# A change to a kernel

A Trainium2 kernel in raw Bass. Each change is traced through the code before it is run; then its result is given, and at the end why.

## The inputs

From the reference program:

~~~python
D_MODEL = 2048
BATCH = 1
SEQ = 256
DEPTH = 1
CHUNK = 64
D_HGRN = D_MODEL // 2
HGRN_HEAD_DIM = 128
HGRN_HEADS = D_HGRN // HGRN_HEAD_DIM
D_POOL = D_MODEL - D_HGRN
POOL_WINDOWS = (2, 4, 8, 16)
N_POOL_GROUPS = len(POOL_WINDOWS)
POOL_GROUP_DIM = D_POOL // N_POOL_GROUPS
D_IN = 4 * D_HGRN + D_POOL
D_FF = 5632
RMS_EPS = 1e-6
kernel_name = "hymba_style_hgrn2_pool_macaron_block"
_drawn_inputs = setup_inputs
def setup_inputs(seed: int = 0) -> dict:
    key = jax.random.key(seed)
    ks = jax.random.split(key, 20)
    n = jax.random.normal
    def gain(k, d):
        return 1.0 + 0.02 * n(k, (DEPTH, d), jnp.float32)
    return {
        "x": n(ks[0], (BATCH, SEQ, D_MODEL), jnp.float32),
        "ffn1_pre_g": gain(ks[1], D_MODEL),
        "ffn1_w_gate": n(ks[2], (DEPTH, D_MODEL, D_FF), jnp.float32) * D_MODEL ** -0.5,
        "ffn1_w_up": n(ks[3], (DEPTH, D_MODEL, D_FF), jnp.float32) * D_MODEL ** -0.5,
        "ffn1_w_down": n(ks[4], (DEPTH, D_FF, D_MODEL), jnp.float32) * D_FF ** -0.5,
        "ffn1_post_g": gain(ks[5], D_MODEL),
        "mix_pre_g": gain(ks[6], D_MODEL),
        "w_in": n(ks[7], (DEPTH, D_MODEL, D_IN), jnp.float32) * D_MODEL ** -0.5,
        "hgrn_lb_logits": n(ks[8], (DEPTH + 1, D_HGRN), jnp.float32),
        "hgrn_g_norm": gain(ks[9], HGRN_HEAD_DIM),
        "w_pool": n(ks[10], (DEPTH, N_POOL_GROUPS, POOL_GROUP_DIM, POOL_GROUP_DIM), jnp.float32) * POOL_GROUP_DIM ** -0.5,
        "pool_scale": gain(ks[11], D_POOL),
        "w_out": n(ks[12], (DEPTH, D_MODEL, D_MODEL), jnp.float32) * D_MODEL ** -0.5,
        "mix_post_g": gain(ks[13], D_MODEL),
        "ffn2_pre_g": gain(ks[14], D_MODEL),
        "ffn2_w_gate": n(ks[15], (DEPTH, D_MODEL, D_FF), jnp.float32) * D_MODEL ** -0.5,
        "ffn2_w_up": n(ks[16], (DEPTH, D_MODEL, D_FF), jnp.float32) * D_MODEL ** -0.5,
        "ffn2_w_down": n(ks[17], (DEPTH, D_FF, D_MODEL), jnp.float32) * D_FF ** -0.5,
        "ffn2_post_g": gain(ks[18], D_MODEL),
    }
def setup_inputs(seed=0):
    import zlib
    import numpy as np
    out = dict(_drawn_inputs(seed))
    spreads = {}
    factors = {'ffn1_pre_g': 3.28,
     'ffn1_post_g': 4.731,
     'hgrn_g_norm': 24.148,
     'pool_scale': 18.369,
     'mix_post_g': 10.977,
     'ffn2_pre_g': 18.521,
     'ffn2_post_g': 35.168}
    for name, (base, spread) in spreads.items():
        noise = np.random.default_rng([zlib.crc32(name.encode()), seed]).standard_normal(out[name].shape)
        drawn = base * np.exp(spread * noise) if base else spread * noise
        out[name] = __import__('jax').numpy.asarray(drawn.astype(out[name].dtype))
    for name, factor in factors.items():
        out[name] = (out[name] * factor).astype(out[name].dtype)
    return out
~~~

## The kernel

This version passes the check below. Parts that the changes do not touch are left out, as marked.

~~~python
import concourse.bass as bass
from concourse import mybir
from concourse.alu_op_type import AluOpType as ALU
from contextlib import ExitStack
P = 128
SEQ, D, FF = 256, 2048, 5632
TOK = SEQ // P
KC = D // P
FC = FF // P
NT = 512
FTILES = FF // NT
DN = D // NT
DH = D // 2
HEADS = DH // P
INTILES = 5 * DH // NT
WINDOWS = (2, 4, 8, 16)
WMAX = max(WINDOWS)
EPS = 1e-6
LEVELS = (1, 2, 4, 8, 16, 32, 64)
RING = 8
AHEAD = 5
SPLIT = 4
UNITS = {1: ((0, 0), (0, 1), (1, 0), (1, 1), (0, 2), (1, 2), (0, 3), (1, 3)),
         2: ((0, 0), (1, 0), (0, 1), (1, 1), (0, 2), (1, 2), (0, 3), (1, 3))}
XCOLS = ((0, 256), (256, 512), (512, 1024), (1024, 1536), (1536, 2048))
NS = 6
PLAIN = KC // 2 - NS
UP = 16 + 2 * PLAIN * (FTILES - 1)
NQ = NS * (FTILES - 1)
U1 = 0
D1 = U1 + UP
IN = D1 + 2 * FC
OUT = IN + 8 * INTILES
U2 = OUT + 2 * KC
D2 = U2 + UP
END = D2 + 2 * FC
RING_ORDER = (6, 5, 2, 3, 7, 0, 1, 4)
def slot(g):
    for b, d in ((U1, D1), (U2, D2)):
        if b + 16 <= g < d:
            return (g - b) % 2
        if b + RING <= g < b + 16:
            return (2, 3, 0, 1, 4, 2, 0, 1)[g - b - RING]
        if b <= g < b + RING:
            return RING_ORDER[g - b]
    return RING_ORDER[(g - (D2 if g >= D2 else D1)) % RING]
LOADS, FREED = [], []
for _g in range(END):
    _same = [i for i in range(_g) if slot(i) == slot(_g)]
    LOADS.append(len(_same) + 1)
    FREED.append(_same[-1] + 1 if _same else 0)
def area(q):
    return (q + 1) % 3
T2, T4, T3, T1, B22, B11, B21 = range(7)
G_FFN1, G_MIX, G_FFN2, LB0, LB1, PSC = 0, 16, 32, 48, 56, 64
VROWS = 72
VEARLY = G_MIX
TB = (4, 5, 6)
JUNK = 7
def build(nc, x_d, g1pre_d, w1g_d, w1u_d, w1d_d, g1post_d, mixpre_d, win_d, lb_d, gnorm_d,
          wpool_d, psc_d, wout_d, mixpost_d, g2pre_d, w2g_d, w2u_d, w2d_d, g2post_d, out_d):
# ... lines 62 to 64 left out
    ACT = mybir.ActivationFunctionType
    AX = mybir.AxisListType
    K = 1024
    base = (nc.sbuf_base + 63) // 64 * 64
    def at(name, kib, shape, dt=f32):
        return nc.alloc_sbuf_tensor_at(name, shape, dt, offset=base + int(kib * K))
    raw = at("raw", 0, [P, RING, 1024])
    wlo = at("wlo", 0, [P, RING, 1024], f32r)
    whi = at("whi", 32, [P, RING, 1024], f32r)
# ... lines 74 to 83 left out
    U = [at(f"U{n}", kib, [P, NT]) for n, kib in enumerate((144, 146, 30, 62))]
# ... lines 85 to 91 left out
    h_d = [nc.dram_tensor(f"gated{f}", (FTILES, P, TOK * NT), f32, kind="Internal").ap() for f in range(2)]
# ... lines 93 to 111 left out
    T = at("T", 64, [P, HEADS, SEQ])
# ... lines 113 to 121 left out
    S = at("S", 124, [P, HEADS, 3 * P])
# ... lines 123 to 125 left out
    with ExitStack() as ctx:
        ps = [ctx.enter_context(nc.psum_tensor(f"ps{i}", [P, NT], f32)) for i in range(8)]
        def sem(name):
            return ctx.enter_context(nc.semaphore(name))
        raw_in = [sem(f"raw_in{i}") for i in range(RING)]
        s_in = [sem("s_in_0"), sem("s_in_1")]
        s_t, s_bhi, s_blo, s_thi, s_tlo = (sem(n) for n in ("s_t", "s_bhi", "s_blo", "s_thi", "s_tlo"))
        sf_ok, sfhi_ok, sprep_ok = sem("sf_ok"), sem("sfhi_ok"), sem("sprep_ok")
        p_done, p1_ok, post_ok = sem("p_done"), sem("p1_ok"), sem("post_ok")
        h_st = [sem("h_st_0"), sem("h_st_1")]
        h_in = [sem("h_in_first"), sem("h_in_odd"), sem("h_in_even")]
        hi_ready, lo_ready = sem("hi_ready"), sem("lo_ready")
        w_used = sem("w_used")
        x_in = [sem(f"x_in{i}") for i in range(len(XCOLS))]
        vec_in, vrest_in, gain_in, mixw_in = sem("vec_in"), sem("vrest_in"), sem("gain_in"), sem("mixw_in")
        ident_ok, consts_ok = sem("ident_ok"), sem("consts_ok")
        vcol_tr, vcol_ok = sem("vcol_tr"), sem("vcol_ok")
        silu_ok, h_ok = sem("silu_ok"), sem("h_ok")
        h_tr, h_hi, h_lo = sem("h_tr"), sem("h_hi"), sem("h_lo")
        y_done, y_free, y_sq = sem("y_done"), sem("y_free"), sem("y_sq")
        ms_ok, r_ok = sem("ms_ok"), sem("r_ok")
        xn_ok, x_sq = sem("xn_ok"), sem("x_sq")
        x_tr, x_hi, x_lo = sem("x_tr"), sem("x_hi"), sem("x_lo")
        u_tr, u_hi, u_lo = sem("u_tr"), sem("u_hi"), sem("u_lo")
        dv, gp = sem("dv"), sem("gp")
        nat_ok, in_tr, in_ev, fk_ok = sem("nat_ok"), sem("in_tr"), sem("in_ev"), sem("fk_ok")
        lb_in, lb_exp = sem("lb_in"), sem("lb_exp")
        lev_ready, lev_done, s_last = sem("lev_ready"), sem("lev_done"), sem("s_last")
        o_done, o_sq, hms_ok, hr_ok, orn_ok = (sem(n) for n in ("o_done", "o_sq", "hms_ok", "hr_ok", "orn_ok"))
        pool_mm, pool_ev, wp_mm, yp_hi, yp_lo = (sem(n) for n in ("pool_mm", "pool_ev", "wp_mm", "yp_hi", "yp_lo"))
        yrec_ok, yr_tr, yr_hi, yr_lo = (sem(n) for n in ("yrec_ok", "yr_tr", "yr_hi", "yr_lo"))
# ... lines 157 to 162 left out
        def flat(ap):
            return ap.rearrange("p a b -> p (a b)")
        def block_sum(ap, part):
            return ap[:, part].rearrange("p a b c -> p (a b c)")
        def stored(f, u):
            return 16 * ((6, 5)[u % 2] * f + u // 2 + 1)
        def back(u):
            return 0 if u == 0 else 2 - u % 2
        def landed(f, u):
            return 16 * (f + 1 if u == 0 else 5 * f + (u + 1) // 2)
        @block.sync
        def _(sp):
            def load(g, src):
                if FREED[g]:
                    sp.wait_ge(w_used, FREED[g])
                dst = raw[:, slot(g), :]
                if src.shape[1] == 2:
                    dst = dst.rearrange("p (c f) -> p c f", c=2)
                sp.dma_start(dst, src).then_inc(raw_in[slot(g)], 16)
            def up(b, w):
                f = 0 if b == U1 else 1
                rows = [m[0].rearrange("(c p) f -> p c f", p=P) for m in w]
                def part(m, pair, j):
                    return rows[m][:, 2 * pair:2 * pair + 2, j * NT:(j + 1) * NT]
                def plain(j, i):
                    for m in range(2):
                        load(b + 16 + 2 * PLAIN * (j - 1) + 2 * i + m, part(m, NS + i, j))
                def sums(j, s):
                    q = NS * (j - 1) + s
                    dst = stg[q % 2]
                    if q >= 2:
                        sp.wait_ge(s_t, NQ * f + q - 1)
                        sp.wait_ge(s_blo, NQ * f + q - 1)
                    else:
                        sp.wait_ge(w_used, b + 5)
                    sp.dma_start(dst[:, 0:2, :], part(1, s, j)).then_inc(s_in[q % 2], 16)
                    sp.dma_start(dst[:, 2:4, :], part(0, s, j)).then_inc(s_in[q % 2], 16)
# ... lines 200 to 220 left out
            def store_h(f, u):
                sp.wait_ge(h_ok, 2 * (FTILES * f + u + 1))
                sp.dma_start(h_d[f][u], flat(gated_h[u % 2][:])).then_inc(h_st[u % 2], 16)
            def load_h(f, u):
                sp.wait_ge(h_st[u % 2], stored(f, u))
                if u >= 3:
                    sp.wait_ge(h_tr, 2 * (FTILES * f + u - 1))
                sp.dma_start(flat(h_back[back(u)][:]), h_d[f][u]).then_inc(h_in[back(u)], 16)
# ... lines 229 to 252 left out
            def load_x(n):
                cols = slice(*XCOLS[n])
                sp.dma_start(x[:, :, cols], xv[:, :, cols]).then_inc(x_in[n], 16)
# ... lines 256 to 273 left out
        def _(pool):
            count = [0]
            def link(ins):
                count[0] += 1
                ins.then_inc(gp, 1)
                pool.wait_ge(gp, count[0])
            link(nc.gpsimd.memset(ident[:], 0.0))
            nc.gpsimd.affine_select(out=ident[:], in_=ident[:], compare_op=ALU.not_equal, fill=1.0, base=0,
                                    pattern=[[-1, P]], channel_multiplier=1).then_inc(ident_ok, 1)
            link(nc.gpsimd.memset(mhalf[:], -0.5))
            def inv_root(n, k, t0=0, t1=TOK):
                pool.wait_ge(ms_ok, n)
                nc.gpsimd.tensor_tensor(rr[:, k, t0:t1], ms[:, k, t0:t1], mhalf[:, t0:t1], ALU.pow).then_inc(r_ok, 1)
            def load_gain(b, gain):
                pool.wait_ge(w_used, b)
                pool.dma_start(gpost[:], gain[0:1, :].broadcast_to([P, D])).then_inc(gain_in, 16)
            def token_sums(f, part):
                if f:
                    pool.wait_ge(u_lo, (23, 28)[part])
                else:
                    pool.wait_ge(x_lo, 3 * part + 3)
                k0 = 6 * part
                if part:
                    pool.wait_ge(gp, count[0])
                link(nc.gpsimd.tensor_tensor(xf[:].rearrange("p n c t -> p (n c) t"), xT_hi[:, k0:k0 + 6, :].bitcast(f32),
                                             xT_lo[:, k0:k0 + 6, :].bitcast(f32), ALU.add))
                a11, a12, a21, a22 = (xf[:, :, c, t * P:(t + 1) * P] for t in range(TOK) for c in range(2))
                link(nc.gpsimd.tensor_tensor(Sf[:, part, 0], a21, a22, ALU.add))
                link(nc.gpsimd.tensor_tensor(Sf[:, part, 1], Sf[:, part, 0], a11, ALU.subtract))
                nc.gpsimd.tensor_tensor(Sf[:, part, 2], a21, a11, ALU.subtract)
                link(nc.gpsimd.tensor_tensor(Sf[:, part, 3], a12, Sf[:, part, 1], ALU.subtract))
                nc.gpsimd.sem_inc(sf_ok, 1)
            def weight_sums(f, q):
                w, r = sraw[area(q)], stg[q % 2]
                pool.wait_ge(s_in[q % 2], 32 * (NQ // 2 * f + q // 2 + 1))
                if q >= 3:
                    pool.wait_ge(p_done, 7 * (NQ * f + q - 2))
                elif q == 1:
                    pool.wait_ge(w_used, (U2 if f else U1) + 14)
                link(nc.gpsimd.tensor_tensor(w[:, T3:T1 + 1, :], r[:, 0:1, :].broadcast_to([P, 2, NT]),
                                             r[:, 1:3, :], ALU.subtract))
                link(nc.gpsimd.tensor_tensor(w[:, T2, :], r[:, 1, :], w[:, T1, :], ALU.subtract))
                nc.gpsimd.tensor_tensor(w[:, T4, :], r[:, 3, :], w[:, T2, :], ALU.subtract).then_inc(s_t, 1)
            token_sums(0, 0)
            token_sums(0, 1)
            weight_sums(0, 0)
            inv_root(1, 0)
            for q in range(1, NQ):
                weight_sums(0, q)
            load_gain(D1, g1post_d)
            inv_root(2, 1, 0, 1)
            inv_root(3, 1, 1, 2)
            pool.wait_ge(w_used, IN)
            pool.dma_start(gn_sb[:], gnorm_d[0:1, :].broadcast_to([P, P])).then_inc(mixw_in, 16)
            pool.dma_start(wp_sb[:], wpool_d[0].rearrange("g (c p) d -> p (g c) d", p=P)).then_inc(mixw_in, 16)
            inv_root(4, 2)
            for wi, w in enumerate(WINDOWS):
                link(nc.gpsimd.memset(band[:, wi, :], 1.0 / w))
                for t in range(w - 1):
                    link(nc.gpsimd.memset(band[:, wi, t:t + 1], 1.0 / (t + 1)))
                for c0, n in ((0, SEQ), (SEQ, P)):
                    b = band[:, wi, c0:c0 + n]
                    link(nc.gpsimd.affine_select(out=b, in_=b, compare_op=ALU.is_ge, fill=0.0, base=0,
                                                 pattern=[[1, n]], channel_multiplier=-1))
                    link(nc.gpsimd.affine_select(out=b, in_=b, compare_op=ALU.is_ge, fill=0.0, base=w - 1,
                                                 pattern=[[-1, n]], channel_multiplier=1))
                    link(nc.gpsimd.tensor_tensor(b[:, 0:P], b[:, 0:P], ident[:], ALU.subtract))
            for li, m in enumerate(LEVELS):
                link(nc.gpsimd.memset(mask[:, li, :], 1.0))
                n = P // (2 * m)
                for blk in range(2):
                    v = mask[:, li, 64 * blk:64 * blk + 64].rearrange("p (j m) -> p j m", m=m)
                    link(nc.gpsimd.affine_select(out=v, in_=v, compare_op=ALU.is_ge, fill=0.0, base=0,
                                                 pattern=[[-2 * m, n], [0, m]], channel_multiplier=1))
                    ins = nc.gpsimd.affine_select(out=v, in_=v, compare_op=ALU.is_ge, fill=0.0, base=m - 1,
                                                  pattern=[[2 * m, n], [0, m]], channel_multiplier=-1)
                    if li < len(LEVELS) - 1 or blk == 0:
                        link(ins)
            ins.then_inc(consts_ok, 1)
            pool.wait_ge(hms_ok, 1)
            nc.gpsimd.tensor_tensor(flat(hrr[:]), flat(hms[:]), mhalf[:], ALU.pow).then_inc(hr_ok, 1)
            load_gain(OUT, mixpost_d)
            inv_root(5, 3, 0, 1)
            inv_root(6, 3, 1, 2)
            token_sums(1, 0)
            token_sums(1, 1)
            weight_sums(1, 0)
            inv_root(7, 4)
            for q in range(1, NQ):
                weight_sums(1, q)
            load_gain(D2, g2post_d)
            inv_root(8, 5, 0, 1)
            inv_root(9, 5, 1, 2)
        @block.scalar
        def _(act):
            def hi(g):
                if g >= END:
                    return
                act.wait_ge(raw_in[slot(g)], 16 * LOADS[g])
                nc.scalar.activation(whi[:, slot(g), :], raw[:, slot(g), :], ACT.Copy).then_inc(hi_ready, 1)
            def plain_hi(b, j, i):
                for m in range(2):
                    hi(b + 16 + 2 * PLAIN * (j - 1) + 2 * i + m)
            def block_hi(f, j, s):
                q = NS * (j - 1) + s
                act.wait_ge(s_in[q % 2], 32 * (NQ // 2 * f + q // 2 + 1))
                if q >= 3:
                    act.wait_ge(p_done, 7 * (NQ * f + q - 2))
                elif q == 1:
                    act.wait_ge(w_used, (U2 if f else U1) + 14)
                nc.scalar.activation(flat(shi[area(q)][:, B22:B21 + 1, :]), flat(stg[q % 2][:, 1:4, :]),
                                     ACT.Copy).then_inc(s_bhi, 1)
            def sum_hi(f, j, s):
                q = NS * (j - 1) + s
                act.wait_ge(s_t, NQ * f + q + 1)
                nc.scalar.activation(flat(shi[area(q)][:, T2:T1 + 1, :]), flat(sraw[area(q)][:, T2:T1 + 1, :]),
                                     ACT.Copy).then_inc(s_thi, 1)
            def token_sums_hi(f, part):
                act.wait_ge(sf_ok, 2 * f + part + 1)
                nc.scalar.activation(block_sum(S_hi, part), block_sum(Sf, part), ACT.Copy).then_inc(sfhi_ok, 1)
            squares = {x_sq: 0, y_sq: 0}
            before = []
            def square(dst, src, signal):
                if before:
                    act.wait_ge(*before[-1])
                squares[signal] += 1
                before.append((signal, squares[signal]))
                nc.scalar.activation(ps[JUNK][:], src, ACT.Square, accum_out=dst).then_inc(signal, 1)
            def x_hi_part(step, g0, s):
                act.wait_ge(x_tr, 8 * step + s + 1)
                for c in range(2):
                    k = 2 * s + c
                    ins = nc.scalar.activation(xT_hi[:, k, :], ps[TB[s % 3]][:, c * SEQ:(c + 1) * SEQ],
                                               ACT.Copy, scale=vcol[:, g0 + k:g0 + k + 1])
                ins.then_inc(x_hi, 1)
            def x_square(n):
                for t in range(TOK):
                    square(ss[:, 0, t, n:n + 1], x[:, t, n * NT:(n + 1) * NT], x_sq)
            def unit_square(k, step, u):
                t, n = UNITS[step][u]
                act.wait_ge(xn_ok, 8 * (step - 1) + u + 1)
                square(ss[:, k, t, n:n + 1], x[:, t, n * NT:(n + 1) * NT], x_sq)
            def unit_hi(step, g0, u):
                t, n = UNITS[step][u]
                act.wait_ge(u_tr, 8 * (step - 1) + u + 1)
                act.wait_ge(xn_ok, 8 * (step - 1) + {0: 3 - step, 4: 6, 6: 8}.get(u, u + 1))
                for c in range(4):
                    k = 4 * n + c
                    ins = nc.scalar.activation(xT_hi[:, k, t * P:(t + 1) * P], ps[TB[u % 3]][:, c * P:(c + 1) * P],
                                               ACT.Copy, scale=vcol[:, g0 + k:g0 + k + 1])
                ins.then_inc(u_hi, 1)
            def hidden_hi(f, u):
                if u == 0:
                    act.wait_ge(p_done, 7 * NQ * (f + 1))
                    act.wait_ge(post_ok, 8 * (FTILES - 1) * (f + 1))
                for c in range(2):
                    act.wait_ge(h_tr, 2 * (FTILES * f + u) + 1 + c)
                    nc.scalar.activation(flat(hT_hi[:, 4 * u + 2 * c:4 * u + 2 * c + 2, :]), ps[4 + c][:],
                                         ACT.Copy).then_inc(h_hi, 1)
            def silu(b, j):
                f, k = (0, 0) if b == U1 else (1, 4)
                act.wait_ge(w_used, b + 16 + 2 * PLAIN * j - 1)
                if j == 0:
                    act.wait_ge(r_ok, 7 if f else 1)
                if j >= 2:
                    act.wait_ge(h_st[j % 2], stored(f, j - 2))
                for t in range(TOK):
                    nc.scalar.activation(gated_h[j % 2][:, t, :], ps[t][:], ACT.Silu,
                                         scale=rr[:, k, t:t + 1]).then_inc(silu_ok, 1)
# ... lines 443 to 469 left out
            def up_tile(b, j):
# ... lines 471 to 486 left out
                else:
                    block_hi(f, j + 1, 0)
                act.wait_ge(p_done, 7 * (NQ * f + NS * j - 1) + 1)
                act.wait_ge(post_ok, 8 * pp)
                nc.scalar.activation(U[0][:], ps[4][:], ACT.Copy).then_inc(p1_ok, 1)
                if last:
# ... lines 493 to 504 left out
            def up(b):
                first_tile(b)
                for j in range(1, FTILES):
                    up_tile(b, j)
            def y_square(k, i, t, n):
                square(ss[:, k, t, 2 * i + n:2 * i + n + 1], ps[2 * n + t][:], y_sq)
            def pair_middle(k, d, b):
                act.wait_ge(y_done, 4 * d + 1)
                y_square(k, 0, 0, 0)
                y_square(k, 0, 1, 0)
                act.wait_ge(w_used, b)
                y_square(k, 0, 0, 1)
                y_square(k, 0, 1, 1)
                hi(b + AHEAD - 1)
            def pair_last(k, d, b, between):
                hi(b + 1)
                for t in range(TOK):
                    for n in range(2):
                        if t and n:
                            act.wait_ge(w_used, b)
                        else:
                            act.wait_ge(y_done, 4 * d + 2 + 2 * t + n)
                        y_square(k, 1, t, n)
                        between(t, n)
            def to_mixer(k, b, g0):
                def between(t, n):
                    if (t, n) == (0, 1):
                        hi(b + 2)
                    if (t, n) == (1, 0):
                        unit_hi(1, g0, 0)
                        hi(b + 3)
# ... lines 536 to 557 left out
                def between(t, n):
                    if (t, n) == (0, 1):
                        hi(b + 2)
                    if (t, n) == (1, 0):
                        unit_hi(2, g0, 0)
                        hi(b + 3)
# ... lines 564 to 580 left out
            def down(b, d, k):
                for i in range(2):
                    for h in range(FC - 1 if i == 0 else FC - SPLIT):
                        hi(b + FC * i + h + AHEAD)
                        if i == 0 and h % 4 == 2 and h // 4 + 1 < FTILES:
                            hidden_hi(0 if b == D1 else 1, h // 4 + 1)
                    if i == 0:
                        pair_middle(k, d, b + FC)
# ... lines 589 to 598 left out
            for p in range(SPLIT, 8 * INTILES):
# ... lines 600 to 634 left out
                if h == 7:
                    act.wait_ge(w_used, IN + 8 * t + 8)
                    if t == 0:
                        act.wait_ge(r_ok, 4)
# ... lines 639 to 662 left out
        def _(dve):
            count = [0]
            V = nc.vector
            def link(ins):
                count[0] += 1
                ins.then_inc(dv, 1)
                dve.wait_ge(dv, count[0])
            def lo(g):
                if g >= END:
                    return
                dve.wait_ge(hi_ready, g + 1)
                V.tensor_tensor(wlo[:, slot(g), :], raw[:, slot(g), :],
                                whi[:, slot(g), :].bitcast(f32), ALU.subtract).then_inc(lo_ready, 1)
            def plain_lo(b, j, i):
                for m in range(2):
                    lo(b + 16 + 2 * PLAIN * (j - 1) + 2 * i + m)
            def block_lo(f, j, s):
                q = NS * (j - 1) + s
                dve.wait_ge(s_bhi, NQ * f + q + 1)
                V.tensor_tensor(flat(slo[area(q)][:, B22:B21 + 1, :]), flat(stg[q % 2][:, 1:4, :]),
                                flat(shi[area(q)][:, B22:B21 + 1, :]).bitcast(f32), ALU.subtract).then_inc(s_blo, 1)
            def sum_lo(f, j, s):
                q = NS * (j - 1) + s
                dve.wait_ge(s_thi, NQ * f + q + 1)
                V.tensor_tensor(flat(slo[area(q)][:, T2:T1 + 1, :]), flat(sraw[area(q)][:, T2:T1 + 1, :]),
                                flat(shi[area(q)][:, T2:T1 + 1, :]).bitcast(f32), ALU.subtract).then_inc(s_tlo, 1)
            def token_sums_lo(f, part):
                dve.wait_ge(sfhi_ok, 2 * f + part + 1)
                V.tensor_tensor(block_sum(S_lo, part), block_sum(Sf, part), block_sum(S_hi, part).bitcast(f32),
                                ALU.subtract).then_inc(sprep_ok, 1)
            def x_lo_part(step, g0, s):
                dve.wait_ge(x_hi, 8 * step + s + 1)
                for c in range(2):
                    k = 2 * s + c
                    ins = V.scalar_tensor_tensor(out=xT_lo[:, k, :], in0=ps[TB[s % 3]][:, c * SEQ:(c + 1) * SEQ],
                                                 scalar=vcol[:, g0 + k:g0 + k + 1], in1=xT_hi[:, k, :].bitcast(f32),
                                                 op0=ALU.mult, op1=ALU.subtract)
                ins.then_inc(x_lo, 1)
            def unit_lo(step, g0, u):
                t, n = UNITS[step][u]
                dve.wait_ge(u_hi, 8 * (step - 1) + u + 1)
                for c in range(4):
                    k = 4 * n + c
                    ins = V.scalar_tensor_tensor(out=xT_lo[:, k, t * P:(t + 1) * P], in0=ps[TB[u % 3]][:, c * P:(c + 1) * P],
                                                 scalar=vcol[:, g0 + k:g0 + k + 1],
                                                 in1=xT_hi[:, k, t * P:(t + 1) * P].bitcast(f32),
                                                 op0=ALU.mult, op1=ALU.subtract)
                    if c % 2:
                        ins.then_inc(u_lo, 1)
            def mean_square(k, signal, n, t0=0, t1=TOK, over=1.0):
                dve.wait_ge(signal, n)
                link(V.tensor_reduce(out=ms[:, k, t0:t1], in_=ss[:, k, t0:t1, :], op=ALU.add, axis=AX.X))
                V.tensor_scalar(ms[:, k, t0:t1], ms[:, k, t0:t1], over / D, over * EPS,
                                ALU.mult, ALU.add).then_inc(ms_ok, 1)
            def hidden_lo(f, u):
                for c in range(2):
                    dve.wait_ge(h_hi, 2 * (FTILES * f + u) + 1 + c)
                    V.tensor_tensor(flat(hT_lo[:, 4 * u + 2 * c:4 * u + 2 * c + 2, :]), ps[4 + c][:],
                                    flat(hT_hi[:, 4 * u + 2 * c:4 * u + 2 * c + 2, :]).bitcast(f32),
                                    ALU.subtract).then_inc(h_lo, 1)
            def gated(b, j):
                f, k = (0, 0) if b == U1 else (1, 4)
                dve.wait_ge(w_used, b + 16 + 2 * PLAIN * j)
                for t in range(TOK):
                    dve.wait_ge(silu_ok, 2 * (FTILES * f + j) + t + 1)
                    h = gated_h[j % 2][:, t, :]
                    V.scalar_tensor_tensor(out=h, in0=ps[2 + t][:], scalar=rr[:, k, t:t + 1], in1=h, op0=ALU.mult, op1=ALU.mult).then_inc(h_ok, 1)
            def combine(f, j):
                pp = (FTILES - 1) * f + j - 1
                def add(out, a, b, products, after=None):
                    dve.wait_ge(p_done, 7 * (NQ * f + NS * j - 1) + products)
                    if after is not None:
                        dve.wait_ge(post_ok, 8 * pp + after)
                    V.tensor_tensor(out[:], a[:], b[:], ALU.add).then_inc(post_ok, 1)
                dve.wait_ge(p1_ok, pp + 1)
                add(U[1], ps[6], U[0], 2)
                add(ps[0], ps[0], U[0], 3)
# ... lines 740 to 770 left out
            def up_tile(b, j):
                f = 0 if b == U1 else 1
                last = j == FTILES - 1
                if j > 1:
                    gated(b, j - 1)
                block_lo(f, j, 2)
                sum_lo(f, j, 2)
                block_lo(f, j, 3)
                plain_lo(b, j, 0)
                block_lo(f, j, 4)
                sum_lo(f, j, 3)
                block_lo(f, j, 5)
                sum_lo(f, j, 4)
                sum_lo(f, j, 5)
                lo(b + 16 + 2 * PLAIN * j - 2)
                if not last:
                    block_lo(f, j + 1, 0)
                lo(b + 16 + 2 * PLAIN * j - 1)
                if last:
                    lo(b + UP)
                combine(f, j)
                if last:
                    lo(b + UP + 1)
                    hidden_lo(f, 0)
                    gated(b, j)
                    lo(b + UP + 2)
                    lo(b + UP + 3)
                    lo(b + UP + 4)
                else:
                    sum_lo(f, j + 1, 0)
                    block_lo(f, j + 1, 1)
                    sum_lo(f, j + 1, 1)
            def up(b):
                first_tile(b)
                for j in range(1, FTILES):
                    up_tile(b, j)
            def y_gain(d, i, t, n):
                c = 2 * i + n
                V.tensor_tensor(yg[d][t, c][:], ps[2 * n + t][:], gpost[:, c * NT:(c + 1) * NT],
                                ALU.mult).then_inc(y_free, 1)
            def pair_middle(d, b):
                for n in range(2):
                    for t in range(TOK):
                        dve.wait_ge(y_sq, 8 * d + 2 * n + t + 1)
                        y_gain(d, 0, t, n)
                lo(b + AHEAD - 1)
            def last_gain(d, t, n):
                dve.wait_ge(y_sq, 8 * d + 5 + 2 * t + n)
                y_gain(d, 1, t, n)
            def token_root(d, k, t):
                mean_square(k, y_sq, 8 * d + 6 + 2 * t, t, t + 1, 1.0 if d == 1 else 4.0)
            def residual(d, k, t, n):
                xt = x[:, t, n * NT:(n + 1) * NT]
                V.scalar_tensor_tensor(out=xt, in0=yg[d][t, n][:], scalar=rr[:, k, t:t + 1], in1=xt,
                                       op0=ALU.mult, op1=ALU.add).then_inc(xn_ok, 1)
            def to_mixer(k, b, g0):
                def unit(u):
                    residual(0, k, *UNITS[1][u])
# ... lines 829 to 863 left out
                def unit(u):
                    residual(1, k, *UNITS[2][u])
# ... lines 866 to 897 left out
            def tail(d, k):
                last_gain(d, 0, 0)
                for t in range(TOK):
                    token_root(d, k, t)
                    last_gain(d, t, 1)
                    dve.wait_ge(y_free, 8 * d + 6 + 2 * t)
                    dve.wait_ge(r_ok, 3 * d + 2 + t)
                    for n in range(DN):
                        residual(d, k, t, n)
                    if t == 0:
                        last_gain(d, 1, 0)
            def down(b, d):
                for i in range(2):
                    for h in range(FC - 1 if i == 0 else FC - SPLIT):
                        lo(b + FC * i + h + AHEAD)
                        if i == 0 and h % 4 == 2 and h // 4 + 1 < FTILES:
                            hidden_lo(0 if b == D1 else 1, h // 4 + 1)
                    if i == 0:
                        dve.wait_ge(gain_in, 16 * (d + 1))
                        pair_middle(d, b + FC)
# ... lines 918 to 924 left out
            def level_pairs(tensor, m):
                return flat(tensor[:]).rearrange("p (g two m) -> p g two m", two=2, m=m)
            def take_level(li):
                m = LEVELS[li]
                dve.wait_ge(lev_done, li + 2)
                for c in range(2):
                    for q in range(4):
                        h = 4 * c + q
                        dst = S[:, h, 0:SEQ].rearrange("p (g two m) -> p g two m", two=2, m=m)[:, :, 1, :]
                        msk = mask[:, li, :].rearrange("p (g m) -> p g m", m=m).bitcast(i32)
                        V.copy_predicated(dst, msk, ps[6 + c][:, P * q:P * (q + 1)].rearrange("p (g m) -> p g m", m=m))
            def next_level(li):
                m = LEVELS[li]
                q, k, f = level_pairs(qP, m), level_pairs(kR, m), level_pairs(T, m)
                n = 1024 // m
                whole = [f[:, :, side, m - 1:m].broadcast_to([P, n, m]) for side in range(2)]
                V.tensor_tensor(q[:, :, 1, :], q[:, :, 1, :], whole[0], ALU.mult)
                ins = V.tensor_tensor(k[:, :, 0, :], k[:, :, 0, :], whole[1], ALU.mult)
                if li < len(LEVELS) - 1:
                    link(ins)
                    ins = V.tensor_tensor(f[:, :, 1, m - 1:m], f[:, :, 1, m - 1:m], f[:, :, 0, m - 1:m], ALU.mult)
                link(ins)
            for p in range(SPLIT, 8 * INTILES):
                t, h = p // 8, p % 8
                if p == 7:
                    l0, l1, tmp, lb, omlb, rec = (lbt[:, n, :] for n in range(6))
                    link(V.tensor_tensor(tmp, vcol[:, LB0:LB0 + 8], vcol[:, LB1:LB1 + 8], ALU.max))
                    V.tensor_tensor(l0, vcol[:, LB0:LB0 + 8], tmp, ALU.subtract)
                    V.tensor_tensor(l1, vcol[:, LB1:LB1 + 8], tmp, ALU.subtract).then_inc(lb_in, 1)
                if p == 8:
                    mean_square(2, x_sq, TOK * DN * 2)
# ... lines 956 to 1025 left out
            for i in range(2):
                for h in range(KC):
                    if i == 0 and h in (0, 4):
                        for c in range(2):
                            dve.wait_ge(yr_hi, h // 2 + c + 1)
                            V.tensor_tensor(flat(yT_lo[:, h + 2 * c:h + 2 * c + 2, :]), ps[4 + h // 2 + c][:],
                                            flat(yT_hi[:, h + 2 * c:h + 2 * c + 2, :]).bitcast(f32),
                                            ALU.subtract).then_inc(yr_lo, 1)
                    if h < (KC - 1 if i == 0 else KC - SPLIT):
                        lo(OUT + KC * i + h + AHEAD)
                if i == 0:
                    dve.wait_ge(gain_in, 32)
                    pair_middle(1, OUT + KC)
            to_ffn2(3, U2, G_FFN2)
            up(U2)
            down(D2, 2)
            tail(2, 5)
        @block.tensor
        def _(pe):
            mm = nc.tensor.matmul
            def three(bank, a_hi, a_lo, s, c0, start, stop, skip=False):
                mm(bank, a_hi, whi[:, s, c0:c0 + NT], start=start, stop=False, skip_group_check=skip)
                mm(bank, a_hi, wlo[:, s, c0:c0 + NT], start=False, stop=False, skip_group_check=skip)
                return mm(bank, a_lo, whi[:, s, c0:c0 + NT], start=False, stop=stop, skip_group_check=skip)
            def narrow_half(g, n, banks):
                pe.wait_ge(lo_ready, g + 1)
                for c in range(2):
                    k = 2 * n + c
                    for t in range(TOK):
                        ins = three(banks[t][:], xT_hi[:, k, t * P:(t + 1) * P], xT_lo[:, k, t * P:(t + 1) * P],
                                    slot(g), c * NT, k == 0, k == KC - 1)
                ins.then_inc(w_used, 1)
            def wide(g, n, t, k, a_hi, a_lo, start=False, stop=False):
                return three(ps[2 * n + t][:], a_hi[:, k, t * P:(t + 1) * P], a_lo[:, k, t * P:(t + 1) * P],
                             slot(g), n * NT, start, stop)
            def wide_start(b, order, a_hi, a_lo, ready):
                for n in range(2):
                    ready(n)
                    for h in range(2):
                        if n == 0:
                            pe.wait_ge(lo_ready, b + h + 1)
                        for t in range(TOK):
                            ins = wide(b + h, n, t, order[h], a_hi, a_lo, start=h == 0)
                        if n:
                            ins.then_inc(w_used, 1)
            def wide_halves(b, order, a_hi, a_lo, before, h0, h1):
                for h in range(h0, h1):
                    before(h)
                    pe.wait_ge(lo_ready, b + h + 1)
                    for n in range(2):
                        for t in range(TOK):
                            ins = wide(b + h, n, t, order[h], a_hi, a_lo)
                    ins.then_inc(w_used, 1)
            def wide_end(b, order, a_hi, a_lo):
                last = len(order) - 1
                pe.wait_ge(lo_ready, b + last + 1)
                for n in range(2):
                    for h in (last - 1, last):
                        for t in range(TOK):
                            ins = wide(b + h, n, t, order[h], a_hi, a_lo, stop=h == last)
                        if n:
                            ins.then_inc(w_used, 1)
                    if n == 0:
                        ins.then_inc(y_done, 1)
            def wide_split(b, order, a_hi, a_lo, between=None):
                last = len(order) - 1
                for t in range(TOK):
                    for n in range(2):
                        for h in range(last - SPLIT + 1, last + 1):
                            if between and t and n and h == last - SPLIT + 2:
                                between()
                            if not t and not n:
                                pe.wait_ge(lo_ready, b + h + 1)
                            ins = wide(b + h, n, t, order[h], a_hi, a_lo, stop=h == last)
                            if t and n:
                                ins.then_inc(w_used, 1)
                        if not (t and n):
                            ins.then_inc(y_done, 1)
            def transpose_unit(step, u):
                t, n = UNITS[step][u]
                pe.wait_ge(xn_ok, 8 * (step - 1) + u + 1)
                if 8 * (step - 1) + u >= 3:
                    pe.wait_ge(u_lo, 16 * (step - 1) + 2 * (u - 2))
                for c in range(4):
                    k = 4 * n + c
                    ins = nc.tensor.transpose(ps[TB[u % 3]][:, c * P:(c + 1) * P], x[:, t, k * P:(k + 1) * P], ident[:])
                ins.then_inc(u_tr, 1)
            def first_halves():
                transpose_unit(1, 1)
                for t in range(TOK):
                    pe.wait_ge(y_free, 5 + 2 * t)
                    for h in range(SPLIT):
                        if (t, h) in ((0, 3), (1, 0), (1, 1), (1, 2)):
                            transpose_unit(1, (h + 3) if t else 2)
                        pe.wait_ge(u_lo, 4 * t + h + 1)
                        if t == 0:
                            pe.wait_ge(lo_ready, IN + h + 1)
                        for c in range(2):
                            k = 2 * h + c
                            ins = three(ps[t][:], xT_hi[:, k, t * P:(t + 1) * P], xT_lo[:, k, t * P:(t + 1) * P],
                                        slot(IN + h), c * NT, k == 0, False)
                        if t:
                            ins.then_inc(w_used, 1)
            def rest_of_units(h):
                if h == SPLIT:
                    transpose_unit(1, 6)
                if h == SPLIT + 1:
                    transpose_unit(1, 7)
                pe.wait_ge(u_lo, 4 * (h // 2) + 3 + h % 2)
            def both_first_halves(b):
                for t in range(TOK):
                    for h in range(SPLIT):
                        i, m = h // 2, h % 2
                        if (t, h) in ((0, 3), (1, 1), (1, 3)):
                            transpose_unit(2, 1 + 2 * t - (h == 1))
                        if i == 0:
                            pe.wait_ge(y_free, 13 + 2 * t + m)
                        if m == 0:
                            pe.wait_ge(u_lo, 16 + 2 * t + i + 1)
                        if t == 0:
                            pe.wait_ge(lo_ready, b + h + 1)
                        for c in range(2):
                            k = 2 * i + c
                            ins = three(ps[2 * m + t][:], xT_hi[:, k, t * P:(t + 1) * P], xT_lo[:, k, t * P:(t + 1) * P],
                                        slot(b + h), c * NT, k == 0, False)
                        if t:
                            ins.then_inc(w_used, 1)
            def transpose_x(s):
                if s in (0, 1, 2, 4, 6):
                    pe.wait_ge(x_in[s if s < 2 else s // 2 + 1], 16)
                if s >= 3:
                    pe.wait_ge(x_lo, s - 2)
                for c in range(2):
                    k = 2 * s + c
                    for t in range(TOK):
                        ins = nc.tensor.transpose(ps[TB[s % 3]][:, c * SEQ + t * P:c * SEQ + (t + 1) * P],
                                                  x[:, t, k * P:(k + 1) * P], ident[:])
                ins.then_inc(x_tr, 1)
            def keep_busy(n):
                for _ in range(n):
                    nc.tensor.transpose(ps[JUNK][:, 0:P], ident[:], ident[:])
            def transpose_tile(src, c0, banks, signal, each):
                for c in range(2):
                    for q in range(2):
                        for t in range(TOK):
                            n = c0 + P * (2 * c + q)
                            ins = nc.tensor.transpose(ps[banks[c]][:, q * SEQ + t * P:q * SEQ + (t + 1) * P],
                                                      src[:, t, n:n + P], ident[:])
                    if each or c:
                        ins.then_inc(signal, 1)
            def hidden(f, u):
                pe.wait_ge(h_in[back(u)], landed(f, u))
                if u:
                    pe.wait_ge(h_lo, 2 * (FTILES * f + u))
                transpose_tile(h_back[back(u)], 0, (4, 5), h_tr, True)
# ... lines 1181 to 1234 left out
                else:
                    for n in (1, 6, 2, 7, 5, 4, 3):
                        product(n, q, False).then_inc(p_done, 1)
            def plain(b, j, i):
                f = 0 if b == U1 else 1
                pp = (FTILES - 1) * f + j - 1
                last = i == PLAIN - 1
                for m in range(2):
                    g = b + 16 + 2 * PLAIN * (j - 1) + 2 * i + m
                    pe.wait_ge(lo_ready, g + 1)
                    for t in range(TOK):
                        fresh = i == 0 and (m, t) == (1, 1)
                        if fresh:
                            pe.wait_ge(h_ok, 2 * (FTILES * f + j))
                        if last:
                            pe.wait_ge(post_ok, 8 * pp + (2, 5, 7, 8)[2 * m + t])
                        for c in range(2):
                            k = 2 * (NS + i) + c
                            ins = three(ps[2 * m + t][:], xT_hi[:, k, t * P:(t + 1) * P], xT_lo[:, k, t * P:(t + 1) * P],
                                        slot(g), c * NT, fresh and c == 0, c == 1 and (last or fresh), True)
                    ins.then_inc(w_used, 1)
                    if last and m == 0 and j == FTILES - 1:
                        pe.wait_ge(post_ok, 8 * pp + 6)
                        hidden(f, 0)
            def up(b):
                f = 0 if b == U1 else 1
                first_tile(b)
                for j in range(1, FTILES):
                    for s in range(3):
                        products(f, j, s)
                    plain(b, j, 0)
                    for s in range(3, NS):
                        products(f, j, s)
                    plain(b, j, 1)
            def second_pair(d, b):
                return lambda n: pe.wait_ge(y_free, 8 * d + 2 + 2 * n)
            def down(b, d, last):
                f = 0 if b == D1 else 1
                order = list(range(FC))
                pe.wait_ge(h_lo, 2 * FTILES * f + 2)
                def ready(n):
                    pe.wait_ge((silu_ok, h_ok)[n], 2 * FTILES * (f + 1))
                def before(h):
                    if h % 4 == 2 and h // 4 + 1 < FTILES:
                        hidden(f, h // 4 + 1)
                    if h % 4 == 0:
                        pe.wait_ge(h_lo, 2 * (FTILES * f + h // 4 + 1))
# ... lines 1282 to 1367 left out
            def ready_first(n):
                pe.wait_ge(nat_ok, 18 + 2 * n)
            def before_first(h):
                if h == 3:
                    pe.wait_ge(yrec_ok, 4)
                    transpose_tile(orn, NT, (6, 7), yr_tr, False)
                if h in (8, 12):
                    pe.wait_ge(yr_lo, 2 * (h // 4 - 1))
# ... lines 1376 to 1384 left out
_INS = ["x", "ffn1_pre_g", "ffn1_w_gate", "ffn1_w_up", "ffn1_w_down", "ffn1_post_g", "mix_pre_g", "w_in",
        "hgrn_lb_logits", "hgrn_g_norm", "w_pool", "pool_scale", "w_out", "mix_post_g", "ffn2_pre_g",
        "ffn2_w_gate", "ffn2_w_up", "ffn2_w_down", "ffn2_post_g"]
_OUTS = [((1, SEQ, D), "float32")]
def kernel(**inputs):
# ... lines 1390 to 1395 left out
    for name in _INS:
        a = _np.ascontiguousarray(inputs[name])
        arrays[f"in_{name}_dram"] = a
        args.append(nc.dram_tensor(f"in_{name}_dram", a.shape, _mybir.dt.from_np(a.dtype), kind="ExternalInput").ap())
    for i, (shape, dtype) in enumerate(_OUTS):
        dt = _mybir.dt.from_np(_np.dtype(dtype))
        args.append(nc.dram_tensor(f"out_{i}_dram", shape, dt, kind="ExternalOutput").ap())
# ... lines 1403 to 1406 left out
~~~

## The check

Each version is built for the chip and then run in the instruction-level simulator with its race detector on. The run must end, and the outputs must be finite and agree with the reference within bounds. A version can fail by a data race, a semaphore race, a deadlock, NaN or inf, wrong values, a read of memory that it has not written, or a refusal by the build. The simulator fills memory that was never written with NaN and refuses most reads of bytes that still belong to an earlier tile. The race detector takes semaphore waits and drains, with what follows from them, as order. Queue order serves between TensorE's matmuls and transposes, except in the row-tile case below; on another engine it does not order a compute instruction's write after an earlier compute instruction's read, whatever the distance. It also counts as data races, when nothing orders them, two engines on one PSUM bank and 32-partition quadrant, reads included; two matmuls from different row tiles of one tiling mode into one bank and quadrant; and two Pool instructions in which different Q7 cores both read or both write the same 16 partitions, the cores being counted from each operand's start partition. A wait on an engine's compute instruction covers its earlier compute instructions. Most reads of SBUF or PSUM bytes last written under another tensor's name are refused, padding included.

## Change 1, to the kernel above

~~~diff
--- before.py
+++ after.py
@@ -134,7 +134,7 @@
         p_done, p1_ok, post_ok = sem("p_done"), sem("p1_ok"), sem("post_ok")
         h_st = [sem("h_st_0"), sem("h_st_1")]
         h_in = [sem("h_in_first"), sem("h_in_odd"), sem("h_in_even")]
-        hi_ready, lo_ready = sem("hi_ready"), sem("lo_ready")
+        hi_ready, lo_ready, pool_lo = sem("hi_ready"), sem("lo_ready"), sem("pool_lo")
         w_used = sem("w_used")
         x_in = [sem(f"x_in{i}") for i in range(len(XCOLS))]
         vec_in, vrest_in, gain_in, mixw_in = sem("vec_in"), sem("vrest_in"), sem("gain_in"), sem("mixw_in")
@@ -314,12 +314,19 @@
                                              r[:, 1:3, :], ALU.subtract))
                 link(nc.gpsimd.tensor_tensor(w[:, T2, :], r[:, 1, :], w[:, T1, :], ALU.subtract))
                 nc.gpsimd.tensor_tensor(w[:, T4, :], r[:, 3, :], w[:, T2, :], ALU.subtract).then_inc(s_t, 1)
+            def plain_lo(b, j):
+                g = b + 16 + 2 * PLAIN * j - 2
+                pool.wait_ge(hi_ready, g + 1)
+                nc.gpsimd.tensor_tensor(wlo[:, slot(g), :], raw[:, slot(g), :],
+                                        whi[:, slot(g), :].bitcast(f32), ALU.subtract).then_inc(pool_lo, 1)
             token_sums(0, 0)
             token_sums(0, 1)
             weight_sums(0, 0)
             inv_root(1, 0)
             for q in range(1, NQ):
                 weight_sums(0, q)
+                if q % NS == NS - 1:
+                    plain_lo(U1, q // NS + 1)
             load_gain(D1, g1post_d)
             inv_root(2, 1, 0, 1)
             inv_root(3, 1, 1, 2)
@@ -361,6 +368,8 @@
             inv_root(7, 4)
             for q in range(1, NQ):
                 weight_sums(1, q)
+                if q % NS == NS - 1:
+                    plain_lo(U2, q // NS + 1)
             load_gain(D2, g2post_d)
             inv_root(8, 5, 0, 1)
             inv_root(9, 5, 1, 2)
@@ -782,7 +791,8 @@
                 block_lo(f, j, 5)
                 sum_lo(f, j, 4)
                 sum_lo(f, j, 5)
-                lo(b + 16 + 2 * PLAIN * j - 2)
+                dve.wait_ge(pool_lo, (FTILES - 1) * f + j)
+                V.sem_inc(lo_ready, 1)
                 if not last:
                     block_lo(f, j + 1, 0)
                 lo(b + 16 + 2 * PLAIN * j - 1)
~~~

### Trace

**Step 1. The diff, in order.**
- Semaphore list: one new semaphore, `pool_lo`, beside `hi_ready` and `lo_ready`.
- Pool block: a new `plain_lo(b, j)` waits on `hi_ready`, reads `raw` and `whi`, writes `wlo` in one slot, and increments `pool_lo`.
- First FFN Pool loop: after `weight_sums(0, q)` with `q % 6 == 5`, a call `plain_lo(U1, q // NS + 1)`.
- Second FFN Pool loop: the same with `U2`.
- Vector `up_tile`: `lo(b + 16 + 2 * PLAIN * j - 2)` goes, with its `hi_ready` wait. A wait on `pool_lo` and a bare `V.sem_inc(lo_ready, 1)` take its place.

**Step 2. Indices and counts.** NS = 6, PLAIN = 8 - 6 = 2, FTILES = 11, NQ = 60. Pool's calls fall at q = 5, 11, ..., 59, giving j = 1, 2, ..., 10. Its index is g = b + 16 + 4j - 2: b + 18 at j = 1, b + 34 at j = 5, b + 54 at j = 10. These are the indices removed from Vector. UP = 16 + 4 * 10 = 56, so the last index is inside the up phase, and the `g >= END` guard that `lo` had is not needed. `pool_lo` reaches 10 after the first FFN and 20 after the second. The waits are 10f + j: 1, 5, 10, then 11, 15, 20. Each wait asks for exactly the increment of its own tile.

**Step 3. Is the operation legal on Pool, with the same values?** The three operands are in SBUF, 128 partitions by 1024 elements, with `whi` viewed as fp32. It is the subtraction that `lo` performs, and no PSUM is touched, so the ban on GpSimd access to PSUM does not arise. All operands start at the same partition as the other full-height Pool work, so each Q7 core keeps its own 16 partitions. `sem_inc` is already used through `nc.gpsimd`. The input bytes are unchanged: `raw` by the SP load, `whi` by Activation under `hi_ready >= g + 1`. The `wlo` bytes are written under the same name as before.

**Step 4. Can Pool overwrite a slot still in use?** For b + 16 and up, `slot` is `(g - b) % 2`, so g = b + 18 is in slot 0, whose previous holder is g - 2 = b + 16. FREED[g] is g - 1. SP executes `sp.wait_ge(w_used, FREED[g])` before the load; Activation waits on `raw_in`; Pool waits on `hi_ready`. Thus Tensor has finished reading `wlo` of g - 2 before Pool writes. Vector's write of that `wlo` precedes Tensor's read through `lo_ready`. At j = 5 and j = 10 the slot and the distance are the same. Closed by `pool.wait_ge(hi_ready, g + 1)`.

**Step 5. Does Tensor see the finished write?** Tensor waits `lo_ready >= g + 1`. The increment for g is now Vector's `sem_inc`, behind `dve.wait_ge(pool_lo, ...)`. The Pool increment is attached to the tensor_tensor itself, so it fires on completion. Tensor's reads then follow Pool's write transitively. The reload of `raw` waits for Tensor's use of g, which is after Pool's read. The next Vector write into that `wlo` slot also follows that use.

**Step 6. Can the bare increment overtake an earlier one?** The Trainium skill's PSUM page says a sequencer instruction can increment while prior engine instructions are still in flight. The preceding `lo_ready` increment is attached to lo(g - 1), the second call of `plain_lo(b, j, 0)`. If it were still pending, Tensor's wait for g - 1, `lo_ready >= g`, could be met by the `sem_inc` instead.

For j = 1 this means lo(b + 17) against the increment for b + 18. Step 4's chain proves only that lo(g - 2) has completed, since `w_used >= g - 1` does not need g - 1. Vector's intervening waits, on `s_bhi` and `s_thi` up to s = 5, also do not prove it: loading stage s = 5 needs `s_blo` only through s = 3, and block_lo(3) comes before lo(g - 1).

A closing chain exists if SP issues `sums(j + 1, 0)` before load(g). With q = 6j its wait is `s_blo >= NQ * f + 6j - 1`, covering block_lo(j, 4). That instruction follows lo(g - 1) on Vector, and a wait on an engine's compute instruction covers its earlier compute instructions. The SP up loop that sets this order is left out (lines 200 to 220), so the order is not established.

**Step 7. Which order would agree with the printed waits?** Stage q = 6j is released by weight_sums(j, 4) and block_lo(j, 4). Weight_sums(j, 4) needs products only through s = 1, and block_lo(j, 4) directly follows `plain_lo(b, j, 0)`. Load(g) needs Tensor to finish the first half of `plain(b, j, 0)`, after products through s = 2. The stage therefore tends to be free earlier, which makes the closing order plausible. This is not a proof. If SP reverses it, the increments are unordered at the first tile, whatever the delay between them.

**Step 8. Does moving the work close a wait cycle?** Pool at the end of tile j waits for hi(g), which needs load(g) and `w_used >= g - 1`. Tensor's part needs products through s = 2 and lo(g - 2), all issued before. Pool has already produced sums through s = 5. Neither weight_sums(j + 1, 0) nor its `p_done` value is required for load(g) by a printed line. A stage load for q = 6j + 2 would need block_lo(j + 1, 0), which Vector issued after lo(g) even before the change, so SP cannot have put that load ahead of g. Parts of Activation's `up_tile` are left out; the printed tail puts `block_hi(f, j + 1, 0)` and the U[0] copy at the tile's end, and Vector's `sum_lo(f, j + 1, 0)` also comes after its `combine`. No printed line closes a cycle.

**Step 9. Neighbours on Pool and Vector.** After Pool's plain_lo comes either the next weight_sums, which writes `sraw`, or load_gain, which writes `gpost` after its own wait. Neither writes `raw`, `whi` or this `wlo` slot. Vector's next lo(g + 1) uses the other slot and still waits for `hi_ready >= g + 2`. Its increment is issued after the `sem_inc`, so it cannot come ahead of it.

**Step 10. Forecast.** Counts, operands, values and buffer reuse close. The riskiest new access is Pool's write into `wlo`, closed by the `hi_ready` wait and by the `pool_lo` wait before `lo_ready` rises. One exposure remains: the bare `sem_inc` on a semaphore whose other increments come on completion. It is ordered if SP stages the next tile's first block before load(g), which the release conditions favour. A pass is the more likely outcome, with a semaphore race on `lo_ready` at the first tile as the alternative.

Verdict before the run: it passes the check (chance of passing: 62 in 100).

### Result

The version failed with a semaphore race.

~~~text
SemaphoreRace: DVE (I-5296) increments semaphore 127:lo_ready from 54 to 55 and is not ordered after PE (I-9173)'s wait for it >= 54, which can be met by DVE (I-5284) (incremented it to 54) and also by this update: on hardware the wait may pass after either.
~~~

## Trying a fix

Step 6 found this fault, but it strikes at j = 10, not j = 1: I-5284 is lo(53), I-5296 the bare increment for g = 54. No sums(11, 0) exists to close its chain. The repair can order that increment after lo(53) completes, directly before `V.sem_inc(lo_ready, 1)` in every tile.

~~~diff
--- before.py
+++ after.py
@@ -793,4 +793,5 @@
                 sum_lo(f, j, 5)
                 dve.wait_ge(pool_lo, (FTILES - 1) * f + j)
+                dve.wait_ge(lo_ready, b + 16 + 2 * PLAIN * j - 2)
                 V.sem_inc(lo_ready, 1)
                 if not last:
~~~

The new wait asks for 54 at j = 10 of the first FFN and for g in general, exactly the increments of indices below g. All come from earlier Vector instructions, so the bare increment follows them and no wait cycle is added. The count rests on one `lo_ready` increment per index, as Tensor's waits assume. A later race in the second FFN or the down phase could still have been hidden, but the printed waits show none. Chance of passing: 89 in 100.

The patched version passed the check.

The pass confirms that a Vector wait on `lo_ready` for g before the bare increment cures the fault, in both FFNs; the patched version was not run on a chip. It keeps the subtraction on Pool and gives up only Vector's freedom to raise the count while its own earlier subtraction runs. "in every tile" is not shown to be needed: before the last tile, SP's left-out order likely closes the chain. No run tested those waits alone.

## Why change 1 failed

An increment that a wait did not count is safe when ordered after that wait, or after the increments it counted. The bare increment had neither. In the passing kernel, `lo` attached every increment to a subtraction on the strict-FIFO Vector queue. The Trainium skill's PSUM page says an increment on a sequencer instruction is no completion signal, so a chip could read stale `wlo`. How often was not run.

The trace in hindsight. Step 6 found the mechanism; steps 7 and 10 misplaced it. Step 7 called the order that closes the chain "plausible", but no trip was made at j = 10, where q would be 60 while `NQ = NS * (FTILES - 1)` is 60 and stages end at q = 59. Stage 59 asks only `s_blo` 58, which block_lo at q = 57 supplies before lo(53). No printed wait closes the last tile, and the printed constants showed before the run that step 6's chain does not exist there.

Step 10's "It is ordered if SP stages the next tile's first block before load(g)" is therefore false at the last tile, which has no next tile. Its "semaphore race on `lo_ready` at the first tile" is false as well: no earlier tile was reported, likely because SP stages the next tile first.

To carry over. When a completion increment is replaced by a bare `sem_inc` on the same semaphore, check, for each wait that does not count it, that the bare increment is ordered either after that wait or after the increments that the wait counts. A wait that proves the previous incrementing instruction finished gives the second order. If the proof leans on the next iteration's work, run the last iteration by hand.
